# A change to a kernel

A Trainium2 kernel in raw Bass. Each change is traced through the code before it is run; then its result is given, and at the end why.

## The inputs

From the reference program:

~~~python
D_MODEL = 1024
BATCH = 1
SEQ = 256
DEPTH = 1
HEAD_DIM = 64
MIX_WIDTH = D_MODEL
WIDTH_A = MIX_WIDTH // 2
WIDTH_B = MIX_WIDTH - WIDTH_A
N_HEADS_A = WIDTH_A // HEAD_DIM
DIFF_V_DIM = 2 * HEAD_DIM
N_HEADS_B = WIDTH_B // DIFF_V_DIM
DILATED_PATTERNS = ((128, 1), (512, 4), (2048, 16))
D_FF = 2816
CONV_WIDTH = 3
NUM_BUCKETS = 32
MAX_DISTANCE = 2048
N_BIAS_HEADS = N_HEADS_A + N_HEADS_B
Q_BLOCK = 128
EPS = 1e-6
NEG = -1e30
PROJ_WIDTH = 3 * WIDTH_A + 2 * N_HEADS_B * 2 * HEAD_DIM + WIDTH_B
CTX_LEN = 256
GRID_W = 64
MIX_WIDTH_2 = D_MODEL
HY_WIDTH = MIX_WIDTH_2 // 2
HG_WIDTH = MIX_WIDTH_2 - HY_WIDTH
HG_HEADS = 4
HG_HEAD_DIM = HG_WIDTH // HG_HEADS
HY_ORDER = 2
HY_SHORT = 3
HY_BANDS = 16
HY_POS_DIM = 2 * HY_BANDS + 1
HY_FILTER_HIDDEN = 64
HY_DECAY_TARGET = 1e-2
HY_FAST_DECAY = 0.3
HY_SLOW_DECAY = 1.5
HY_WINDOW_SHIFT = 0.05
CHUNK = 64
N_EXPERTS = 16
CAPACITY_FACTOR = 2
EXPERT_FF = 2 * D_MODEL
IN_COLS = 3 * HY_WIDTH + 5 * HG_WIDTH
def setup_inputs(seed=0):
    out = dict(first_inputs(seed))
    for name, value in second_inputs(seed + 1).items():
        if name != "x":
            out[name + "_2"] = value
    return out
def setup_inputs(seed=0):
    import zlib
    import numpy as np
    out = dict(_drawn_inputs(seed))
    spreads = {}
    factors = {'norm1_g': 3.06,
     'q_norm_a': 7.298,
     'k_norm_a': 8.0,
     'q_norm_b': 6.647,
     'k_norm_b': 6.339,
     'lambda_k1': 7.873,
     'lambda_q2': 8.0,
     'lambda_k2': 8.0,
     'conv_b': 4.768,
     'ctx_2': 8.0,
     'c_ctx_2': 8.0,
     'ada_b_2': 3.243,
     'norm1_g_2': 3.586,
     'hy_conv_b_2': 8.0,
     'hy_freq1_2': 8.0,
     'hy_freq2_2': 8.0,
     'hy_norm_g_2': 6.25,
     'hg_lb_2': 8.0,
     'hg_norm_g_2': 8.0,
     'norm2_g_2': 6.467}
    for name, (base, spread) in spreads.items():
        noise = np.random.default_rng([zlib.crc32(name.encode()), seed]).standard_normal(out[name].shape)
        drawn = base * np.exp(spread * noise) if base else spread * noise
        out[name] = __import__('jax').numpy.asarray(drawn.astype(out[name].dtype))
    for name, factor in factors.items():
        out[name] = (out[name] * factor).astype(out[name].dtype)
    return out
~~~

## The kernel

This version passes the check below. Parts that the changes do not touch are left out, as marked.

~~~python
from contextlib import ExitStack
import numpy as np
import concourse.bass as bass
from concourse import mybir
F32 = mybir.dt.float32
U32 = mybir.dt.uint32
ACT = mybir.ActivationFunctionType
ALU = mybir.AluOpType
AX = mybir.AxisListType
P = 128
D = 1024
T = 256
TT = T // P
KT = D // P
# ... lines 15 to 19 left out
HG = 4
C = 512
# ... lines 22 to 52 left out
CHAINS = {
# ... lines 54 to 56 left out
    "hgrn_norm": ("hgrn_done", "o_sq", "o_inv", "o_rstd", "o_normed", "o_turned", "hgrn_ready"),
    "router": ("logits_part", "logits_copied", "logits_done", "row_inv", "row_rstd"),
# ... lines 59 to 69 left out
def units_of():
# ... lines 71 to 80 left out
    u += [("wout2", i) for i in range(4)]
    return u
def accumulators():
# ... lines 84 to 96 left out
    j += [("wout2", "dve")] * 4 + [("xnat", "act")] * 4
    return j
def constants():
# ... lines 100 to 130 left out
    deltas = np.abs(np.linspace(lo, hi, C, dtype=f))
# ... lines 132 to 134 left out
    return {"k_sel": sel, "k_sq0": sq0, "k_sq": sq.transpose(1, 0, 2), "k_oh": oh, "k_cnt": cnt.astype(f),
            "k_dft": dft, "k_z": z.T, "k_win": win.reshape(P, TT, C)}
# ... lines 137 to 163 left out
def filter_rows(v, z):
# ... lines 165 to 168 left out
    return sine, w3.reshape(64, 2, 2 * C).transpose(1, 0, 2).reshape(P, 2, C)
def two_blocks_kernel(nc, a, out):
# ... lines 171 to 184 left out
    unit_jobs = {"win", "wout", "wup", "win2", "wout2", "wdn"}
    ctx = ExitStack()
    with ctx:
        def sb(name, shape, dt=F32):
            return ctx.enter_context(nc.sbuf_tensor(name, shape, dt))
        class Sems(dict):
            def __missing__(self, name):
                if name in CHAIN_OF:
                    return self[CHAIN_OF[name]]
                if name in AGAIN:
                    return self[AGAIN[name][0]]
                self[name] = ctx.enter_context(nc.semaphore(name))
                return self[name]
        S = Sems()
        ring = sb("ring", [P, RING, 2048])
        tok = sb("tok", [P, 3, KT, T])
        hn, hc, hT = tok[:, 0, :, :], tok[:, 1, :, :], tok[:, 2, :, :]
        sq0 = sb("sq0", [P, NSQ])
        cols = sb("cols", [P, NCOLS])
        colA, colB = cols[:, O_A:O_B], cols[:, O_B:O_SEL]
        more = sb("more", [P, 4096])
        colC, colD = more[:, 0:NC_], more[:, NC_:NCONV]
        mod1 = sb("mod1", [P, 48])
        mod2 = sb("mod2", [P, 48, 2])
        gain = sb("gain", [P, 5, KT])
        small = sb("small", [P, 104])
        side = sb("side", [P, 3 * T + 8 * C])
        rs = side[:, 0:3 * T].rearrange("p (a t) -> p a t", a=3)
        HR, HI = (side[:, c0:c0 + 4 * C].rearrange("p (a b c) -> p a b c", a=2, b=2) for c0 in (3 * T, 3 * T + 4 * C))
        arena = sb("arena", [P, 96 * 256])
        def at(kb, *dims):
            n = 1
            for x in dims:
                n *= x
            v = arena[:, int(kb * 256):int(kb * 256) + n]
            if len(dims) == 1:
                return v
            names = "abcd"[:len(dims)]
            return v.rearrange("p (" + " ".join(names) + ") -> p " + " ".join(names),
                               **{names[i]: dims[i] for i in range(len(dims))})
        ident, ones, blk = sq0[:, SQ_ID:SQ_ID + P], sq0[:, SQ_ONE:SQ_ONE + P], sq0[:, SQ_BLK:SQ_BLK + P]
        places_of = sq0[:, SQ_COL:SQ_COL + CAP]
        xnat = at(0, TT, D)
        hf, hsd = at(16, TT, 4, C), at(32, 2, TT, 2, C)
        winw, w3w, sint = at(48, TT, C), at(52, 2, C), at(60, 4, T)
        biasW, cntW = at(68, 12, T + P), at(86, T + P)
        dftE, t12, ohw = at(88, 2, TT, P), at(92, 512), at(94, 512)
        sinew, relw = at(64, T + 3 * 64), at(66, 12)
        zw, w1w, w2w = sinew[0:33, 0:T], sinew[0:33, T:T + 64], sinew[0:64, T + 64:T + 192]
        lamw = HR[:, 0, 0, 0:4 * HD].rearrange("p (a b) -> p a b", a=4)
        skipw = HR[:, 1, :, :]
        habs = at(32, TT, 4, C)
        qk, vnat = at(0, 8, 2, T), at(52, TT, D)
        sS, sE, sC = at(24, 2, 2, T), at(28, 2, 2, T), at(32, 2, 2, T)
        pT, oT = at(38, 2, 4, P), at(42, KT, T)
        sqq, rq = at(68, 2, 512), at(72, 2, 512)
        sqh = [at(kb, 512) for kb in (68, 70, 72, 74, 64, 66, 48, 50)]
        hinv = (at(76, 512), at(16, 512))
        each, eachc = at(18, P), at(18.5, 2)
        modrA, modrB = at(60, 512), at(40, 512)
        awide, asum = (at(8, 2048), at(16, 2048), at(0, 2048)), at(82, 2048)
        cond1a, cond1b, cond2 = HI[:, 1, 1, 0:256].rearrange("p (k r) -> p k r", k=KT), at(94, KT, 32), at(92, KT, 32)
        rsc = at(95, T)
        aT, tconv = at(60, FT, T), at(0, 2, 4, T)
        masks, dft, unat = at(0, NL, P), at(16, 4, TT, P), at(24, TT, 3 * C)
        Y, y1, y2, znat, tcv = at(36, 2, TT, C), at(44, TT, C), at(48, TT, C), at(52, TT, C), at(56, 2, 2, T)
        qT, gateT, fT, U, vx, ksum = at(60, HG, T), at(64, HG, T), at(68, 2, HG, T), at(76, 2, TT, C), at(92, TT, C), at(88, HG, T)
# ... lines 252 to 259 stand in the diff
        xrow, rowcol, ge = Hf[:, 256:512], Hf[:, 1024:1056], Hf[:, 512:768].rearrange("p (t n) -> p t n", t=TT)
        yTh = Hf[:, 0:1024].rearrange("p (h t) -> p h t", h=HG)
        sA = actv = Hf[:, 1024:1536]
        ys, hTe = actv, If[:, 512:1024].rearrange("p (c t) -> p c t", c=4)
        dg = If[:, 0:1024].rearrange("p (k n) -> p k n", k=KT)
        rws, rwg, rw = (If[:, c0:c0 + 256].rearrange("p (k e) -> p k e", k=KT) for c0 in (1024, 1280, 1536))
        gn4 = If[:, 1024:1280].rearrange("p (t r c) -> p t r c", t=TT, r=4)
        g2b = If[:, 1280:1792]
        aff, lg = (If[:, c0:c0 + 32].rearrange("p (t e) -> p t e", t=TT) for c0 in (1792, 1888))
        ohx, bsb, rr = If[:, 1824:1888].rearrange("p (t c) -> p t c", t=TT), If[:, 1920:1936], If[:, 1936:1940]
        m8 = If[0:NE, 1984:1992]
        rmx, rsm, fs, fr = If[:, 1992:1994], If[:, 1994:1996], If[:, 1996:2000], If[:, 2000:2002]
        outw = hT[:, :, :].rearrange("p a b -> p (a b)").rearrange("p (t d) -> p t d", t=TT)
        L = ctx.enter_context(nc.psum_tensor("L", [P, 4, 512], F32))
        X = ctx.enter_context(nc.psum_tensor("X", [P, 4, 512], F32))
        PTB = L[:, 0, :]
        PVB = L[:, 1, 0:P]
        def mod_turned(g):
            return L[:, 3, :] if g in (1, 2) else X[:, 3, :]
        def mod_cols(g, x):
            return mod_turned(g).rearrange("p (h c r) -> p c h r", h=4, c=4)[:, :, :, x]
        def by_group(v):
            return v.rearrange("p (c h) -> p c h", h=4)
        PICKB, TURNB, GATEB = X[:, 3, 0:T], X[:, 3, T:2 * T], X[:, 3, 0:T]
        LOGB, BIASB = X[:, 0, 0:64].rearrange("p (t e) -> p t e", t=TT), X[:, 2, 0:NE]
        MODROWS = [("ada", i) for i in range(24)] + [("ada2", i) for i in range(24)]
        def mod_rows(g):
            if g == 0:
                return X[:, 1, :], HI[:, 1, 0, :]
            return (L[:, 2, :], modrA) if g < 3 else (X[:, 1, :], modrB)
        csil = small[:, 0:8]
        csil2 = small[:, 8:24].rearrange("p (k c) -> p k c", c=2)
        qgain = small[:, 24:28]
        subg = small[:, 28:29]
        neglam = small[:, 29:30]
        mx, nmx = small[:, 32:36], small[:, 36:40]
        zs, rz = small[:, 40:44], small[:, 44:48]
        lamr = small[0:1, 48:52]
        frs = small[:, 52:56]
        o4, o4b = small[:, 56:64], small[:, 64:72]
        hys, hyr = small[:, 72:74], small[:, 74:76]
        gainP, shiftP = small[:, 32:40], small[:, 40:48]
        gainH, shiftH = small[:, 0:8], small[:, 8:16]
        gain_of, shift_of = (v.rearrange("p (x q) -> p x q", x=2).unsqueeze(3).broadcast_to([P, 2, 4, CAP]) for v in (gainP, shiftP))
        idle = small[:, 100:101]
        bnd = colB[:, B_LB:B_LB + 16]
        lbc, omc, ksc, nksc = small[:, 92:100], bnd[:, 8:16], small[:, 76:84], small[:, 84:92]
        sels = cols[:, O_SEL:O_SEL + 25]
        sele = sels[:, 8:25]
        def ctx_bank(e):
            return X[:, 2 * (e % 2), :]
        block = ctx.enter_context(nc.Block())
        def reached(eng, step):
            chain = CHAIN_OF[step]
            eng.wait_ge(S[chain], CHAINS[chain].index(step) + 1)
        def again(eng, name, n):
            eng.wait_ge(S[name], AGAIN[name][1] + n)
        UPS = [(i, g) for i in range(FT // 2) for g in range(2)]
        NUP = len(UPS)
        upin = at(32, 4, 4, P)
        upsum = (at(24, 4, 4, P), at(50, 4, 4, P), at(42, 4, 4, P))
        upkept = (at(58, T), at(59, T), at(90, T))
        uppart = at(91, T)
        def up_weights(n, m, k):
            i, g = UPS[n]
            w = slot(upos[("wup", i + g * (FT // 2))]).rearrange("p (k n) -> p k n", k=KT)
            return w[:, 4 * k:4 * k + 4, m * P:m * P + P]
        def up_bank(n, m, t):
            return L[:, pos["wup"][n] % 4, m * T + t * P:m * T + t * P + P]
        def up_landed(eng, n):
            i, g = UPS[n]
            landed(eng, upos[("wup", i + g * (FT // 2))])
        FIRST = (4 - len(units)) % RING
        def slot(n):
# ... lines 334 to 341 stand in the diff
        def mslot(g, u):
            u = 0 if g == NPAIR else u % 2
            return PAIR[g % NPAIR][:, u * 2048:u * 2048 + 2048]
        def pair_landed(eng, g):
            eng.wait_ge(S[f"pair{g % NPAIR}_landed"], 16 * (g // NPAIR + 1))
        def paired_rows(v, k):
            return v[:, 256 * (k // 2):256 * (k // 2) + 256].rearrange("p (m x) -> p x m", x=2)[:, k % 2, :]
        def landed(eng, n):
            eng.wait_ge(S[f"slot{n % RING}_landed"], 16 * (n // RING + 1))
        def out_of_bank(eng, name, i=0):
            who, n = emptied[pos[name][i]]
            eng.wait_ge(S["lin_emptied_by_" + who], n)
        XB = [L[:, pos["xnat"][n] % 4, :] for n in range(4)]
        def lin_free(pe, j):
            if j >= 4:
                who, n = emptied[j - 4]
                pe.wait_ge(S["lin_emptied_by_" + who], n)
        UNIT_SRC = {"ada": "w_ada", "ada2": "ada_w_2", "win": "w_in", "wout": "w_out", "wup": "w_up",
                    "win2": "w_in_2", "cin": "w_in_2", "wout2": "w_out_2"}
        def quarters(v, m):
            return v.rearrange("p h t -> p (h t)").rearrange("p (b q m) -> p b q m", q=4, m=m)
        def parity(v, x):
            return v.rearrange("p (j s) -> p s j", s=2)[:, x, :]
        @block.sync
        def _(sp):
            w13 = [a[w].rearrange("l e (j p x) n -> (l e) j p (x n)", j=4, x=2) for w in ("exp_w1_2", "exp_w3_2")]
            w2 = a["exp_w2_2"].rearrange("l e (j p x) n -> (l e) j p (x n)", j=4, x=4)
            NP13 = 8
            def expert_pair(g):
                e, q = g // NQ, g % NQ
                w, j = (w13[q % 2], q // 2) if q < NP13 else (w2, q - NP13)
                if g < LASTG:
                    sp.dma_start(PAIR[g % NPAIR], w[e, j, :, :]).then_inc(S[f"pair{g % NPAIR}_landed"], 16)
                    return
                sp.dma_start(mslot(g, 0), w[e, j, :, 0:2048]).then_inc(S[f"pair{g % NPAIR}_landed"], 16)
                for c in range(2):
                    sp.dma_start(mslot(g, 1)[:, c * D:c * D + D], w[e, j, :, 2048 + c * D:2048 + c * D + D]).then_inc(S[f"last_half{c}_landed"], 16)
            sp.dma_start(xnat[:, :, :], a["x"].rearrange("b (t p) d -> p (b t) d", p=P)).then_inc(S["x_landed"], 16)
            for n, (kind, i) in enumerate(units):
                if n >= RING:
                    sp.wait_ge(S["unit_done"], n - RING + 1)
                if kind == "wdn":
                    src = a["w_down"].rearrange("l (k p) n -> p (l k) n", p=P)[:, 2 * i:2 * i + 2, :]
                    dst = slot(n).rearrange("p (k n) -> p k n", k=2)
                elif kind in ("ada", "ada2"):
                    q, k = i // KT, i % KT
                    src = a[UNIT_SRC[kind]][0, k * P:k * P + P, 2048 * q:2048 * q + 2048]
                    dst = slot(n)
                else:
                    src = a[UNIT_SRC[kind]][i, :, :]
                    dst = slot(n)
                sp.dma_start(dst, src).then_inc(S[f"slot{n % RING}_landed"], 16)
                if n == upos[("wdn", 1)] + RING:
                    sp.wait_ge(S["ffn_act"], FT // 2)
                    expert_pair(0)
                if n == 16:
                    out_of_bank(sp, "rel")
                    sp.dma_start(rel_dram, t12[0:12, :].unsqueeze(1).broadcast_to([12, P, 512])).then_inc(S["rel_stored"], 16)
            sp.wait_ge(S["y_nat"], 1)
            expert_pair(1)
            sp.wait_ge(S["hynat_done"], 6)
            expert_pair(2)
            sp.wait_ge(S["unit_done"], upos[("win2", WIN2[13])] + 1)
            expert_pair(3)
            sp.wait_ge(S["gram_done"], NG)
            expert_pair(4)
            sp.wait_ge(S["pairs_ready"], NG - 1)
# ... lines 409 to 421 stand in the diff
            sp.wait_ge(S["gate_rows"], 1)
            reached(sp, "places_turned")
            for c in range(2):
                sp.dma_start(EARLY[c], w13[0][1, 0, :, c * D:c * D + D]).then_inc(S["early_landed"], 16)
            sp.wait_ge(S["expert_unit_done"], 1)
            sp.dma_start(mslot(NPAIR, 1), w13[0][1, 0, :, 2048:4096]).then_inc(S[f"pair{NPAIR % NPAIR}_landed"], 16)
            for g in range(NPAIR + 1, NE * NQ):
                sp.wait_ge(S["expert_unit_done"], 2 * (g - NPAIR + 1))
                expert_pair(g)
            sp.wait_ge(S["expert_unit_done"], 2 * (LASTG + 1 - NPAIR + 1))
            sp.dma_start(fgb, bass.AP(tensor=a["final_g_2"].tensor, offset=0, ap=[[0, P], [1, D]])).then_inc(S["final_g_landed"], 16)
            for t in range(TT):
                for n in range(2):
                    sp.wait_ge(S["out_ready"], 2 * t + n + 1)
                    sp.dma_start(out[0, t * P:t * P + P, n * 512:n * 512 + 512], outw[:, t, n * 512:n * 512 + 512]).then_inc(S["out_stored"], 16)
            sp.wait_ge(S["out_stored"], 32 * TT)
        @block.gpsimd
        def _(pool):
            def load(dst, src, name):
                pool.dma_start(dst, src).then_inc(S[name], 16)
            load(relw[0:32, :], a["rel_bias"], "small_landed")
            load(ohw[0:32, :], a["k_oh"], "small_landed")
            for i, name in enumerate(("lambda_q1", "lambda_k1", "lambda_q2", "lambda_k2")):
                load(lamw[0:1, i, :], a[name], "small_landed")
            load(skipw[0:1, :, :], a["hy_bias_2"], "small_landed")
            pool.wait_ge(S["slot7_landed"], 16)
            load(hc[:, :, :], a["p_ctx"], "ctx_landed")
            load(dftE[:, :, :, :], a["k_dft"][:, 0:2, :, :], "dftE_landed")
            load(cntW[:, :], a["k_cnt"], "counts_landed")
            reached(pool, "filt_abs")
            G = nc.gpsimd.tensor_tensor
            G(habs[:, 0, :, :], habs[:, 0, :, :], habs[:, 1, :, :], ALU.add).then_inc(S["filt_summed"], 1)
            pool.wait_ge(S["filt_summed"], 1)
            G(habs[:, 1, 0:2, :], habs[:, 0, 0:4:2, :], habs[:, 0, 1:4:2, :], ALU.add).then_inc(S["filt_summed"], 1)
            pool.wait_ge(S["rel_stored"], 16)
            pool.wait_ge(S["cond_ready"], 1)
            nc.gpsimd.tensor_copy(cond1b, csil.unsqueeze(2).broadcast_to([P, KT, 32])).then_inc(S["cond_repeated"], 1)
            nc.gpsimd.tensor_copy(cond2.rearrange("p k (r c) -> p k r c", c=2), csil2.unsqueeze(2).broadcast_to([P, KT, 16, 2])
                                  ).then_inc(S["cond_repeated"], 1)
            pool.wait_ge(S["scores_done"], 16)
            def ada_load(j):
                if j == 2:
                    pool.wait_ge(S["ffn_act"], FT // 2)
                if j >= 3:
                    pool.wait_ge(S["ada_summed"], j - 2)
                q, k = SUMMED[j] // KT, SUMMED[j] % KT
                pool.dma_start(awide[j % 3], a["ada_w_2"][0, k * P:k * P + P, 2048 * q:2048 * q + 2048]).then_inc(S[f"ada{j % 3}_landed"], 16)
            def up_sums(n):
                w, v = upsum[n % 3], lambda m, k: up_weights(n, m, k)
                up_landed(pool, n)
                if n >= 3:
                    again(pool, "up_second", n - 2)
                G(w[:, 0, :, :], v(1, 0), v(1, 1), ALU.add).then_inc(S["up_sums"], 1)
                again(pool, "up_sums", 3 * n + 1)
                G(w[:, 1, :, :], w[:, 0, :, :], v(0, 0), ALU.subtract).then_inc(S["up_sums"], 1)
                again(pool, "up_sums", 3 * n + 2)
                G(w[:, 3, :, :], v(0, 1), w[:, 1, :, :], ALU.subtract).then_inc(S["up_sums"], 1)
            ada_load(0)
            ada_load(1)
            pool.wait_ge(S["o_copied"], 16)
            for n in range(NUP):
                if n == 1:
                    again(pool, "up_inputs", 2)
                up_sums(n)
            for j in range(2, len(SUMMED)):
                ada_load(j)
# ... lines 488 to 519 left out
        def _(act):
# ... lines 521 to 526 left out
            load(more[:, 0:NCONV], a["p_conv"], "filter_landed")
            load(w3w[:, :, :], a["p_third"], "filter_landed")
            load(winw[:, :, :], a["k_win"], "filter_landed")
            def squares(last_job):
                for i in range(4):
                    out_of_bank(act, last_job, i)
                    A(hn[:, 2 * i:2 * i + 2, :], hT[:, 2 * i:2 * i + 2, :], ACT.Square).then_inc(S["norm_squares"], 1)
# ... lines 534 to 555 left out
            for k in range(KT):
                act.wait_ge(S["norm_scaled"], k + 1)
                A(hn[:, k, :], hn[:, k, :], ACT.Identity, bias=mod1[:, k:k + 1]).then_inc(S["norm_ready"], 1)
            def filters_abs():
                reached(act, "filt_windowed")
                A(at(32, TT * 4 * C), at(16, TT * 4 * C), ACT.Abs).then_inc(S["filt_abs"], 1)
# ... lines 562 to 610 left out
            def context_squares(i):
                act.wait_ge(S["unit_done"], upos[("win", 11)] + 1)
                act.wait_ge(S["ctx_landed"], 16)
                sq = A(hn[:, 2 * i:2 * i + 2, :], hc[:, 2 * i:2 * i + 2, :], ACT.Square)
# ... lines 615 to 656 left out
            def norm_act(tag, last_job, shift):
# ... lines 658 to 660 left out
                for k in range(KT):
                    act.wait_ge(S["norm_scaled"], NORMS.index(tag) * KT + k + 1)
                    A(hn[:, k, :], hn[:, k, :], ACT.Identity, bias=shift(k)).then_inc(S["norm_ready"], 1)
# ... lines 664 to 680 left out
            for s_ in range(NUP + 3):
# ... lines 682 to 687 left out
                if s_ >= 4 and s_ % 2 == 0:
# ... lines 689 to 691 left out
                    if 5 <= i < 9:
                        for k in (2 * i - 10, 2 * i - 9):
                            act.wait_ge(S["ctx_scaled"], k + 1)
                            A(hc[:, k, :], hc[:, k, :], ACT.Identity, bias=mod2[:, k, 1:2]).then_inc(S["ctx_ready"], 1)
# ... lines 696 to 703 left out
            for c in range(6):
# ... lines 705 to 707 left out
                if c < 4:
                    d = c // 2
                    forgotten(ctx_bank(c), fC, d, c % 2, "ctx_emptied", c + 1)
                    for h in (2 * (c % 2), 2 * (c % 2) + 1):
                        kept(uC[:, d, h, :], fC[:, d, h, :], HG * d + h)
                        last = decayed(fC[:, d, h, :], HG * d + h)
# ... lines 714 to 747 left out
            def forget(i):
                d = i // 2
                forgotten(unit_out("f", i), fT, d, i % 2, "lin_emptied_by_act", emptied[pos["f"][i]][1])
                for h in (2 * (i % 2), 2 * (i % 2) + 1) if i < 3 else (2,):
                    for x in range(2):
                        kept(parity((uA[0] if x == d else uB)[:, h, :], x), parity(fT[:, d, h, :], x), HG * d + h)
                        last = decayed(parity(fT[:, d, h, :], x), HG * d + h)
# ... lines 755 to 776 left out
            for i in range(2):
                A(vx[:, :, 256 * i:256 * i + 256], unit_out("i", i).rearrange("p (t c) -> p t c", t=TT),
                  ACT.Copy).then_inc(S["lin_emptied_by_act"], 1)
                if i == 0:
                    act.wait_ge(S["gram_done"], NG)
                    for t in range(TT):
                        A(AT[:, t, :, (1 - t) * P:(1 - t) * P + P], X[:, GRAM_BANK[NG - 1] + t, :].rearrange("p (h t) -> p h t", h=HG),
# ... lines 784 to 786 left out
            reached(act, "hgrn_done")
            A(osq[:, :, :].rearrange("p a b -> p (a b)"), X[:, 0:2, :].rearrange("p a b -> p (a b)"), ACT.Square).then_inc(S["o_sq"], 1)
# ... lines 789 to 791 left out
            for i in range(4):
                out_of_bank(act, "wout2", i)
                A(xsq[:, 2 * i:2 * i + 2, :], hT[:, 2 * i:2 * i + 2, :], ACT.Square).then_inc(S["row_squares"], 1)
# ... lines 795 to 800 left out
            for n in range(4):
                act.wait_ge(S["nat_done"], n + 1)
                A(x2[:, n // 2, (n % 2) * 512:(n % 2) * 512 + 512], XB[n], ACT.Copy, scale=rr[:, n // 2:n // 2 + 1]).then_inc(S["lin_emptied_by_act"], 1)
# ... lines 804 to 826 left out
        def _(dve):
# ... lines 828 to 884 left out
            for k in range(KT):
                done(V.scalar_tensor_tensor(hn[:, k, :], hT[:, k, :], gain[:, 0, k:k + 1], rs[:, 2, :], ALU.mult, ALU.mult), "norm_scaled")
            window(4)
            def invert_sums():
                for o in range(2):
                    dve.wait_ge(S["l1_done"], o + 1)
                    inv = at(60 + 2 * o, C)
# ... lines 892 to 894 left out
            def normalise_filters():
                for o in range(2):
                    inv = at(60 + 2 * o, C)
# ... lines 898 to 910 left out
            def unmask_bias():
                dve.wait_ge(S["bias_landed"], 16)
                dve.wait_ge(S["counts_landed"], 16)
                link(V.tensor_scalar(at(62, T + P), cntW[:, :], 0.5, -1.0, ALU.is_lt, ALU.mult))
                for h in range(NHA):
                    last = V.scalar_tensor_tensor(biasW[:, h, :], at(62, T + P), 1e30, biasW[:, h, :], ALU.mult, ALU.add)
# ... lines 917 to 927 left out
                    done(V.tensor_tensor(h[:, o, 1, :], e_, o_, ALU.subtract), "lin_emptied_by_dve")
# ... lines 929 to 1005 left out
                dve.wait_ge(S["pv_done"], p + 1)
                done(V.tensor_copy(oT[:, (4 if isb else 0) + x, t * P:t * P + P], PVB), "o_copied")
            def first_mods(g):
                dve.wait_ge(S["mod_cols_done"], g + 1)
                c0 = 16 * g
                done(V.tensor_tensor(by_group(mod1[:, c0:c0 + 16]), mod_cols(g, 0), by_group(colA[:, A_BADA + c0:A_BADA + c0 + 16]), ALU.add), "mods_ready")
            pair_max(0)
            pair_max(1)
            for p in range(18):
                if p < 16:
                    pair_inverse(p)
                if p + 2 < 16:
                    pair_max(p + 2)
                if p >= 2:
                    pair_out(p - 2)
                if p == 11:
                    first_mods(1)
            first_mods(2)
            dve.wait_ge(S["mods_ready"], 2)
            done(V.scalar_tensor_tensor(gain[:, 1, :], mod1[:, 32:40], 1.0, colA[:, A_G2:A_G2 + 8], ALU.add, ALU.mult), "mods_ready")
            dve.wait_ge(S["mods_ready"], 3)
            reached(dve, "ctx_sq")
            done(V.tensor_reduce(rs[:, 0, :], hn.rearrange("p k t -> p t k"), AX.X, ALU.add), "ctx_part")
            def flat(v):
                return v.rearrange("p a b -> p (a b)")
            def second_mods(q):
                dve.wait_ge(S["mod_cols_done"], q + 4)
                for x in range(2):
                    last = V.tensor_tensor(by_group(mod2[:, 16 * q:16 * q + 16, x]), mod_cols(q + 3, x),
                                           by_group(colB[:, B_ADA + 16 * q:B_ADA + 16 * q + 16]), ALU.add)
                last.then_inc(S["second_mods"], 1)
                dve.wait_ge(S["second_mods"], q + 1)
                if q == 0:
                    V.scalar_tensor_tensor(gain[:, 2, :], mod2[:, 8:16, 0], 1.0, colB[:, B_G1:B_G1 + 8], ALU.add, ALU.mult)
                    link(V.scalar_tensor_tensor(gain[:, 3, :], mod2[:, 8:16, 1], 1.0, colB[:, B_G1:B_G1 + 8], ALU.add, ALU.mult))
                if q == 2:
                    V.tensor_copy(shiftH.rearrange("p (h j) -> p h j", h=2), mod2[:, 24:32, 0].rearrange("p (j h) -> p h j", h=2))
                    link(V.scalar_tensor_tensor(gain[:, 4, :], mod2[:, 32:40, 0], 1.0, colB[:, B_G2:B_G2 + 8], ALU.add, ALU.mult))
                    done(V.tensor_copy(gainH.rearrange("p (h j) -> p h j", h=2), gain[:, 4, :].rearrange("p (j h) -> p h j", h=2)), "last_gain")
            for g in range(2):
                dve.wait_ge(S["sub_sum"], g + 1)
                link(V.tensor_scalar(rq[:, g, :], X[:, g, :], 1.0 / P, EPS, ALU.mult, ALU.add))
                done(V.reciprocal(rq[:, g, :], rq[:, g, :]), "sub_inv")
            for g in range(2):
                dve.wait_ge(S["sub_rstd"], g + 1)
                o_ = oT[:, 4 + 2 * g:6 + 2 * g, :].rearrange("p a b -> p (a b)")
                done(V.scalar_tensor_tensor(o_, o_, subg, rq[:, g, :], ALU.mult, ALU.mult), "sub_ready")
            reached(dve, "ctx_sum")
            link(V.tensor_scalar(rs[:, 0, :], X[:, 2, 0:T], 1.0 / D, EPS, ALU.mult, ALU.add))
            done(V.reciprocal(rs[:, 1, :], rs[:, 0, :]), "ctx_inv")
            def norm_partial(kind, i):
                if i in (1, 2):
                    dve.wait_ge(S["norm_squares"], (4 if kind == "wout" else 8) + i + 1)
                    last = V.tensor_tensor(hn[:, 0:2, :], hn[:, 0:2, :], hn[:, 2 * i:2 * i + 2, :], ALU.add)
                    link(last)
                if i == 2:
                    done(V.tensor_tensor(hn[:, 0, :], hn[:, 0, :], hn[:, 1, :], ALU.add), "norm_partial")
            def residual(kind, gate):
                for i in range(4):
                    j = pos[kind][i]
                    if kind == "wdn":
                        dve.wait_ge(S["down_done"] if i < 3 else S["unit_done"], i + 1 if i < 3 else upos[("wdn", FT // 2 - 1)] + 1)
                    else:
                        dve.wait_ge(S["unit_done"], upos[(kind, i)] + 1)
                    for m in range(2):
                        k = 2 * i + m
                        last = V.scalar_tensor_tensor(hT[:, k, :], L[:, j % 4, m * T:m * T + T], gate(k), hT[:, k, :],
                                                      ALU.mult, ALU.add)
                    done(last, "lin_emptied_by_dve")
                    norm_partial(kind, i)
                out_of_bank(dve, kind, 3)
            residual("wout", lambda k: mod1[:, 16 + k:17 + k])
            def norm_dve(tag, g):
                dve.wait_ge(S["norm_sum"], NORMS.index(tag) + 1)
                link(V.tensor_scalar(rs[:, 0, :], X[:, 0, 0:T], 1.0 / D, EPS, ALU.mult, ALU.add))
                done(V.reciprocal(rs[:, 1, :], rs[:, 0, :]), "norm_inverse")
                dve.wait_ge(S["norm_root"], NORMS.index(tag) + 1)
                for k in range(KT):
                    done(V.scalar_tensor_tensor(hn[:, k, :], hT[:, k, :], gain[:, g, k:k + 1], rs[:, 2, :], ALU.mult, ALU.mult), "norm_scaled")
            norm_dve("n2", 1)
            def ada_sum(j):
                k = SUMMED[j] % KT
                dve.wait_ge(S[f"ada{j % 3}_landed"], 16 * (j // 3 + 1) + (AGAIN["ada2_landed"][1] if j % 3 == 2 else 0))
                if j:
                    dve.wait_ge(S["ada_summed"], j)
                if k == 0 and j:
                    dve.wait_ge(S["ada_folded"], 1)
                c_ = csil2[:, k, 0:1]
                if k == 0:
                    done(V.tensor_scalar(asum, awide[j % 3], c_, None, ALU.mult), "ada_summed")
                else:
                    done(V.scalar_tensor_tensor(asum, awide[j % 3], c_, asum, ALU.mult, ALU.add), "ada_summed")
            def up_inputs():
                B = lambda k, t: hn[:, 4 * k:4 * k + 4, t * P:t * P + P]
                dve.wait_ge(S["norm_ready"], KT + 4)
                done(V.tensor_tensor(upin[:, 0, :, :], B(0, 1), B(0, 0), ALU.subtract), "up_inputs")
                dve.wait_ge(S["norm_ready"], 2 * KT)
                again(dve, "up_inputs", 1)
                done(V.tensor_tensor(upin[:, 1, :, :], B(1, 1), upin[:, 0, :, :], ALU.subtract), "up_inputs")
                done(V.tensor_tensor(upin[:, 2, :, :], B(1, 1), B(0, 1), ALU.subtract), "up_inputs")
                again(dve, "up_inputs", 2)
                done(V.tensor_tensor(upin[:, 3, :, :], B(1, 0), upin[:, 1, :, :], ALU.subtract), "up_inputs")
            def up_sum3(n):
                up_landed(dve, n)
                if n >= 3:
                    again(dve, "up_third", n - 2)
                else:
                    dve.wait_ge(S["unit_done"], upos[("wout", 3)] + 1)
                done(V.tensor_tensor(upsum[n % 3][:, 2, :, :], up_weights(n, 0, 0), up_weights(n, 1, 0), ALU.subtract), "up_sum3")
            def up_top(n):
                again(dve, "up_copied", n + 1)
                done(V.tensor_tensor(up_bank(n, 0, 0), up_bank(n, 0, 0), upkept[n % 3][:, 0:P], ALU.add), "up_top")
            def up_right(n):
                again(dve, "up_second", n + 1)
                v = uppart[:, (n % 2) * P:(n % 2) * P + P]
                link(V.tensor_tensor(v, up_bank(n, 1, 0), upkept[n % 3][:, P:T], ALU.add))
                done(V.tensor_tensor(up_bank(n, 0, 1), up_bank(n, 0, 1), v, ALU.add), "up_right")
            def up_corner(n):
                again(dve, "up_third", n + 1)
                done(V.tensor_tensor(up_bank(n, 1, 1), up_bank(n, 1, 0), upkept[n % 3][:, P:T], ALU.add), "up_corner")
            def taps(n):
                i, g = UPS[n]
                j = pos["wup"][n]
                dve.wait_ge(S["tap1"], 2 * n + 2)
                for m in range(2):
                    c = 2 * (i + g * (FT // 2)) + m
                    o_ = tconv[:, i % 2, 2 * g + m, :]
                    u_ = L[:, j % 4, m * T:m * T + T]
                    last = V.scalar_tensor_tensor(o_[:, 1:T], u_[:, 0:T - 1], colC[:, C_W0 + c:C_W0 + c + 1], o_[:, 1:T], ALU.mult, ALU.add)
                link(last)
                for m in range(2):
                    c = 2 * (i + g * (FT // 2)) + m
                    o_ = tconv[:, i % 2, 2 * g + m, :]
                    u_ = L[:, j % 4, m * T:m * T + T]
                    last = V.scalar_tensor_tensor(o_[:, 0:T - 1], u_[:, 1:T], colD[:, D_W2 + c:D_W2 + c + 1], o_[:, 0:T - 1], ALU.mult, ALU.add)
                done(last, "lin_emptied_by_dve")
            def gated(i):
                dve.wait_ge(S["gate_silu"], i + 1)
                done(V.tensor_tensor(aT[:, 2 * i:2 * i + 2, :], tconv[:, i % 2, 2:4, :], tconv[:, i % 2, 0:2, :], ALU.mult), "ffn_act")
                if 5 <= i < 9:
                    for k in (2 * i - 10, 2 * i - 9):
                        done(V.scalar_tensor_tensor(hc[:, k, :], hc[:, k, :], gain[:, 3, k:k + 1], rsc[:, :], ALU.mult, ALU.mult), "ctx_scaled")
# ... lines 1148 to 1168 left out
            def climb(m, f, k, q=None):
                def half(v, d, x):
                    return blocks(flat(v[:, d, :, :]), m)[:, :, x, :]
                def product(d, x):
                    return blocks(flat(f[:, d, :, :]), m)[:, :, x, 0:1].broadcast_to([P, HG * T // (2 * m), m])
# ... lines 1174 to 1203 left out
            def spectra(o):
# ... lines 1205 to 1218 left out
                V.tensor_tensor(y2[0:1, :, :], U[0:1, 1, :, :], h0.unsqueeze(1).broadcast_to([1, 2, C]), ALU.mult)
# ... lines 1220 to 1229 left out
            def gated(o, dst, name):
                dve.wait_ge(S["idft_done"], o + 1)
                out_of_bank(dve, "hynat", 3 if o == 0 else 5)
                done(V.tensor_tensor(dst[:, :, :], X[:, 0:2, :], unat[:, :, C + C * o:2 * C + C * o], ALU.mult), name)
            def gather(n):
# ... lines 1235 to 1237 left out
                for t in range(TT):
                    a_ = AT[:, t, :, t * P:t * P + P]
                    x_ = X[:, GRAM_BANK[n] + t, :].rearrange("p (h t) -> p h t", h=HG)
                    if n == 0:
                        last = V.tensor_copy(a_, x_)
                    else:
                        last = V.copy_predicated(a_, masks[:, n - 1, :].bitcast(U32).unsqueeze(1).broadcast_to([P, HG, P]), x_)
                done(last, "pairs_ready")
            def level(n):
# ... lines 1247 to 1251 left out
                for to, x, by, y in ((then, 0, fwd, 1), (then, 3, bwd, 2), (other, 1, bwd, 0), (other, 2, fwd, 3)):
                    if x == 1:
                        dve.wait_ge(S["middle_copied"], n)
                    last = V.tensor_tensor(to[:, :, x, :], now[:, :, x, :], by[:, :, y, 0:1].broadcast_to([P, HG * T // (4 * m), m]), ALU.mult)
# ... lines 1256 to 1268 left out
            c_ = 2 * HG - 1
            for x in range(2):
                f_ = parity(fT[:, 1, HG - 1, :], x)
                V.tensor_scalar(parity((uA[0] if x == 1 else uB)[:, HG - 1, :], x), f_, nksc[:, c_:c_ + 1], ksc[:, c_:c_ + 1], ALU.mult, ALU.add)
# ... lines 1273 to 1286 left out
            gated(1, ynat, "y_nat")
# ... lines 1288 to 1295 left out
            for t in range(TT):
                last = V.tensor_tensor_reduce(ysq[:, t, :], ynat[:, t, :], ynat[:, t, :], 1.0, 0.0, ALU.mult, ALU.add, hys[:, t:t + 1])
            link(last)
            link(V.tensor_scalar(hyr, hys, 1.0 / C, EPS, ALU.mult, ALU.add))
            done(V.reciprocal(hyr, hyr), "hy_inv")
            reached(dve, "hy_rstd")
            for t in range(TT):
                last = V.tensor_scalar(ynat[:, t, :], ynat[:, t, :], hyr[:, t:t + 1], None, ALU.mult)
            done(last, "y_normed")
            reached(dve, "y_turned")
            for c in range(HG):
# ... lines 1307 to 1311 left out
            link(V.tensor_reduce(o4, osq[:, :, :].rearrange("p t (h v) -> p (t h) v", h=HG), AX.X, ALU.add))
# ... lines 1313 to 1315 left out
            done(V.tensor_tensor(onat[:, :, :].rearrange("p t (h v) -> p (t h) v", h=HG), X[:, 0:2, :].rearrange("p t (h v) -> p (t h) v", h=HG),
                                 o4.unsqueeze(2).broadcast_to([P, TT * HG, P]), ALU.mult), "o_normed")
            reached(dve, "o_turned")
            for h in range(HG):
                last = V.scalar_tensor_tensor(yTg[:, h, :], X[:, 2 + h // 2, (h % 2) * T:(h % 2) * T + T], colB[:, B_GN:B_GN + 1],
# ... lines 1321 to 1326 left out
            residual("wout2", lambda k: mod2[:, 16 + k, 0:1])
            dve.wait_ge(S["bias_done"], 1)
            done(V.tensor_copy(bsb, BIASB), "bias_copied")
            reached(dve, "logits_part")
# ... lines 1331 to 1406 left out
        def _(pe):
# ... lines 1408 to 1428 left out
            def sum_squares():
                for k in range(KT):
                    if k % 2 == 0:
                        pe.wait_ge(S["norm_squares"], k // 2 + 1)
                    last = MM(X[:, 0, 0:T], ones, hn[:, k, :], start=(k == 0), stop=(k == KT - 1))
                last.then_inc(S["norm_sum"], 1)
            def sum_partial(n):
                pe.wait_ge(S["norm_partial"], n)
                pe.wait_ge(S["norm_squares"], 4 * n + 4)
                for k in (0, KT - 2, KT - 1):
                    last = MM(X[:, 0, 0:T], ones, hn[:, k, :], start=(k == 0), stop=(k == KT - 1))
                last.then_inc(S["norm_sum"], 1)
            def normed(n):
                waited = []
                def tile(k):
# ... lines 1444 to 1446 left out
                    return hn[:, k, :]
# ... lines 1448 to 1495 left out
            def features(kind, i, j, src):
                n = upos[(kind, i)]
# ... lines 1498 to 1504 left out
            def tokens(kind, i, j, src, t):
                n = upos[(kind, i)]
# ... lines 1507 to 1540 left out
            for i in range(12):
                if i in (4, 5, 10, 11):
                    tokens("win", i, pos["win"][i], hn, 0)
# ... lines 1544 to 1547 left out
                    tokens("win", i, pos["win"][i], hn, 1)
# ... lines 1549 to 1584 left out
            def pv(p):
# ... lines 1586 to 1589 left out
                if isb:
                    for kt in range(TT):
                        last = MM(PVB, vnat[:, kt, C + x * P:C + x * P + P], pT[:, b, kt, :], start=(kt == 0), stop=(kt == 1), skip_group_check=True)
# ... lines 1593 to 1683 left out
            def ctx_half(c, x):
# ... lines 1685 to 1690 left out
                for k in range(KT):
                    wk, hk = (w[:, k, x * P:x * P + P], hc[:, k, :]) if c < 4 else (hc[:, k, x * P:x * P + P], w[:, k, :])
# ... lines 1693 to 1723 left out
            def ctx_keys_turned():
                pe.wait_ge(S["ctx_keys"], 1)
                for n in range(4):
                    bank = ctx_free(6 + n)
                    for h in range(HG):
                        last = nc.tensor.transpose(bank[:, h * P:h * P + P], uC[:, n // 2, h, (n % 2) * P:(n % 2) * P + P], ident)
                    last.then_inc(S["ctx_turned"], 1)
            def ctx_state(d):
                if d == 0:
                    pe.wait_ge(S["ctx_emptied"], 10)
                for h in range(HG):
# ... lines 1735 to 1777 left out
            def half(name, i, x):
# ... lines 1779 to 1784 left out
                for k in range(KT):
                    if name == "i":
                        wk, hk = hn[:, k, x * P:x * P + P], w[:, k, :]
# ... lines 1788 to 1813 left out
            def crossed(h, t, m):
                v = vT[:, 0, h, t * P:t * P + P]
                return bass.AP(tensor=v.tensor, offset=v.offset, ap=[list(v.ap[0]), [2 * m, P // (2 * m)], [HG * T + m, 2], [1, m]])
            def gram(n):
# ... lines 1818 to 1824 left out
                for t in range(TT):
                    for h in range(HG):
# ... lines 1827 to 1846 left out
            forward_dft(0, lambda t: unat[:, t, 0:C])
# ... lines 1848 to 1877 left out
            for c in range(HG):
                for t in range(TT):
                    last = nc.tensor.transpose(X[:, 2 + c // 2, (c % 2) * T + t * P:(c % 2) * T + t * P + P], ynat[:, t, c * P:c * P + P], ident)
# ... lines 1881 to 1884 left out
            for t in range(TT):
                for h in range(HG):
# ... lines 1887 to 1891 left out
            last.then_inc(S["hgrn_done"], 1)
            def wout2_part(i, ks):
                n, j = upos[("wout2", i)], pos["wout2"][i]
# ... lines 1895 to 1897 left out
                for m in range(2):
                    for k in ks:
                        last = MM(L[:, j % 4, m * T:m * T + T], w[:, k, m * P:m * P + P], yTh[:, k, :] if k < HG else yTg[:, k - HG, :],
# ... lines 1901 to 1904 left out
            for i in range(4):
                wout2_part(i, range(HG))
                if i == 2:
                    reached(pe, "o_normed")
                    for h in range(HG):
                        for t in range(TT):
                            last = nc.tensor.transpose(X[:, 2 + h // 2, (h % 2) * T + t * P:(h % 2) * T + t * P + P], onat[:, t, h * P:h * P + P], ident)
                    last.then_inc(S["o_turned"], 1)
            reached(pe, "hgrn_ready")
            def router_part(i):
                out_of_bank(pe, "wout2", i)
# ... lines 1916 to 1920 left out
                for x in range(2):
                    last = quarter(2 + x, rowcol, xsq[:, 2 * i + x, :])
                if i == 3:
                    last.then_inc(S["router"], 1)
            def token_major(n):
                lin_free(pe, pos["xnat"][n])
                out_of_bank(pe, "wout2", 2 * (n % 2) + 1)
# ... lines 1928 to 1932 left out
            wout2_part(0, range(HG, KT))
            MM(BIASB, ones, bsb, start=True, stop=True).then_inc(S["bias_done"], 1)
            pe.wait_ge(S["row_column"], 2)
            for i in range(1, 4):
                wout2_part(i, range(HG, KT))
# ... lines 1938 to 1964 left out
            def expert_pick(e):
                for t in range(TT):
                    for q in range(4):
                        last = MM(PICKB[CAP * q:CAP * q + CAP, :], ohx[:, t, :], x2[:, t, T * q:T * q + T], start=(t == 0), stop=(t == TT - 1),
# ... lines 1969 to 2047 left out
def kernel(**inputs):
# ... lines 2049 to 2061 left out
    for name, value in list((n, inputs[n]) for n in INPUTS if n not in COLUMN_INPUTS + LAID_INPUTS) + laid:
        v = _np.ascontiguousarray(value)
        arrays[f"in_{name}_dram"] = v
        args[name] = nc.dram_tensor(f"in_{name}_dram", v.shape, _mybir.dt.from_np(v.dtype), kind="ExternalInput").ap()
    out = nc.dram_tensor("out_0_dram", (1, T, D), F32, kind="ExternalOutput").ap()
# ... lines 2067 to 2069 left out
~~~

## The check

Each version is built for the chip and then run in the instruction-level simulator with its race detector on. The run must end, and the outputs must be finite and agree with the reference within bounds. A version can fail by a data race, a semaphore race, a deadlock, NaN or inf, wrong values, a read of memory that it has not written, or a refusal by the build. The simulator fills memory that was never written with NaN and refuses most reads of bytes that still belong to an earlier tile. The race detector takes semaphore waits and drains, with what follows from them, as order. Queue order serves between TensorE's matmuls and transposes, except in the row-tile case below; on another engine it does not order a compute instruction's write after an earlier compute instruction's read, whatever the distance. It also counts as data races, when nothing orders them, two engines on one PSUM bank and 32-partition quadrant, reads included; two matmuls from different row tiles of one tiling mode into one bank and quadrant; and two Pool instructions in which different Q7 cores both read or both write the same 16 partitions, the cores being counted from each operand's start partition. A wait on an engine's compute instruction covers its earlier compute instructions. Most reads of SBUF or PSUM bytes last written under another tensor's name are refused, padding included.

## Change 1, to the kernel above

~~~diff
--- before.py
+++ after.py
@@ -252,8 +252,8 @@
         fC, uC, kC, vC = at(24, 2, HG, T), at(32, 2, HG, T), at(44, 2, TT, C), at(52, TT, C)
         uA, uB, Sst, AT = [at(4, HG, T), at(20, HG, T)], at(8, HG, T), at(84, 2, HG, P), at(76, TT, HG, T)
         vT = hc.rearrange("p (d h) t -> p d h t", d=2)
-        ynat, ysq, osq, onat, yTg = at(88, TT, C), at(68, TT, C), at(68, TT, C), at(72, TT, C), at(88, HG, T)
-        xsq, x2 = at(80, KT, T), hn.rearrange("p k t -> p (k t)").rearrange("p (t d) -> p t d", t=TT)
+        ynat, ysq, osq, onat, yTg = at(88, TT, C), at(68, TT, C), at(68, TT, C), at(72, TT, C), hc[:, 0:HG, :]
+        xsq, x2 = hn, hn.rearrange("p k t -> p (k t)").rearrange("p (t d) -> p t d", t=TT)
         Hf, If = side[:, 3 * T:3 * T + 4 * C], side[:, 3 * T + 4 * C:3 * T + 8 * C]
         EARLY = (side[:, 0:1024], side[:, 3 * T + 3 * C:3 * T + 5 * C])
         xe = Hf[:, 768:1024].rearrange("p (x q c) -> p x q c", x=2, q=4)
@@ -334,8 +334,8 @@
             return ring[:, (n + FIRST) % RING, :]
         def two_slots(s_):
             return ring[:, s_:s_ + 2, :].rearrange("p a b -> p (a b)")
-        PAIR = (more[:, :], at(32, 4096), at(48, 4096), two_slots(4), at(16, 4096), at(0, 4096), two_slots(6), at(64, 4096), two_slots(0), two_slots(2),
-                at(80, 4096), tok[:, 1:3, :, :].rearrange("p a k t -> p (a k t)"))
+        PAIR = (more[:, :], at(32, 4096), at(48, 4096), two_slots(4), at(16, 4096), at(0, 4096), two_slots(6), at(80, 4096), at(64, 4096), two_slots(0),
+                two_slots(2), tok[:, 1:3, :, :].rearrange("p a k t -> p (a k t)"))
         NQ = EU // 2
         LASTG = NE * NQ - 1
         fgb = PAIR[(LASTG + 1) % NPAIR][:, 0:D]
@@ -409,13 +409,13 @@
             expert_pair(5)
             sp.wait_ge(S["unit_done"], upos[("win2", WIN2[15])] + 1)
             expert_pair(6)
+            reached(sp, "hgrn_done")
+            expert_pair(7)
             reached(sp, "hgrn_ready")
-            expert_pair(7)
+            expert_pair(8)
             sp.wait_ge(S["unit_done"], upos[("wout2", 1)] + 1)
-            expert_pair(8)
+            expert_pair(9)
             sp.wait_ge(S["unit_done"], upos[("wout2", 3)] + 1)
-            expert_pair(9)
-            reached(sp, "logits_part")
             expert_pair(10)
             sp.wait_ge(S["nat_done"], 4)
             expert_pair(11)
~~~

### Trace

1. The diff, hunk by hunk.
 - Views: `yTg` moves from `at(88, HG, T)` to `hc[:, 0:HG, :]`, and `xsq` from `at(80, KT, T)` to `hn`, which `x2` already aliases.
 - `PAIR`: `at(80, 4096)` moves from index 10 to 7. `at(64)`, `two_slots(0)` and `two_slots(2)` become 8, 9 and 10.
 - SP: pair 7 is issued after `hgrn_done`, 8 after `hgrn_ready`, 9 after `wout2` 1, and 10 after `wout2` 3. The wait on `logits_part` goes.

2. Pair 7 covers 80 to 96 KiB: the upper half of `AT` (76–84), `Sst` (84–88), `ynat` (88–92) and `vx` (92–96). The PE transposes `ynat` before the hgrn matmuls, whose last one increments `hgrn_done`. The Trainium skill states that matmuls complete in program order, so those PE reads are finished. DVE's last write of `ynat` is `y_normed`, which precedes the transposes along the chain. The later buffers `osq` (68–72) and `onat` (72–76) lie outside. Both former users of 80–92 in the tail, `xsq` and `yTg`, have moved. The printed lines close this.

3. Pair 8 covers 64 to 80, holding `gateT`, `osq`, `onat` and part of `AT`. It had index 7 and waited on `hgrn_ready`; it still does. Pair 9 is ring slots 0 and 1 with the wait for `wout2` 1, and pair 10 is slots 2 and 3 with the wait for `wout2` 3; both keep their former waits. `logits_part` had protected `xsq` at 80–88, which no longer lives there. With 8 pairs from w13 and 4 from w2, NQ is 12, so `(LASTG + 1) % NPAIR` is 192 % 12 = 0 and `fgb` stays in `more`. Each index has its own landed semaphore; no count shifts.

4. `yTg` in `hc` is [128, 4, 256], the same shape, 4-byte and SBUF. It overlays `vT[:, 0]`, read by `crossed` in the gram matmuls. DVE writes `yTg` after `reached(dve, "o_turned")`, a later PE increment, so those reads are over. Its readers are `wout2_part(i, range(HG, KT))`, after `hgrn_ready`. Pair 11 overwrites `hc` only after `nat_done` 4. The lines placing the token-major calls are partly left out, but the old `hT` half of pair 11 already rests on that wait, and each `token_major` waits for `out_of_bank(pe, "wout2", 2 * (n % 2) + 1)`; so part 3's bank has been emptied and the `yTg` reads are done. Closed.

5. `xsq` and `x2` now share bytes. Quarter n of `x2` is flat columns 512n to 512n+511, exactly `xsq[:, 2n:2n+2]`. ScalarE's copy uses `rr` as scale, and the router chain is `logits_done`, `row_inv`, `row_rstd`, after the `i == 3` increment of `router_part`. The squares are therefore consumed before scaling factors exist. This hazard closes on that chain.

6. Who else touches `hn` while `xsq` is live? Act does, for i = 0: `out_of_bank(act, "wout2", 0)`, then Square into `hn[:, 0:2, :]`. DVE runs `residual("wout2", ...)`, whose loop ends with `done(last, "lin_emptied_by_dve")` and then `norm_partial(kind, i)`. That function has no guard on kind. For "wout2" at i = 1 it waits `norm_squares` at 8 + 1 + 1 = 10, and at i = 2 at 11. Three rounds of four squares (initial, wout, wdn) give 12, so both waits are met long before. They do not concern `row_squares`, which the new writes increment.

7. By trips. i = 0: DVE empties bank 0; Act may square into `hn[:, 0:2]`; DVE does no partial. i = 1: DVE empties bank 1, then executes `V.tensor_tensor(hn[:, 0:2, :], hn[:, 0:2, :], hn[:, 2:4, :], ALU.add)`. Act's Square into `hn[:, 0:2]` waited only for the first emptying, and its Square into `hn[:, 2:4]` waits only for the second, which DVE signals before the add. Nothing orders either pair. i = 2 repeats it with `hn[:, 4:6]` and then adds row 1 into row 0. i = 3 does nothing. Before the change these sums fell on dead `hn`, with `xsq` safely at 80 KiB.

8. Could a wait elsewhere order them? On DVE between the emptying and the add there is only the `norm_squares` wait; Act's printed loop has only `out_of_bank`. A redefinition of `norm_partial` or `residual` in left-out lines cannot be excluded, but the printed definitions are the ones in force.

9. Weighing: the pair moves and `yTg` close. The unordered ScalarE and VectorE accesses to `hn` exist on every schedule, ahead of the router result. Rows 0 and 1 of the squares may also be summed twice, so wrong row norms would follow, but the detector should meet the race first. Forecast: a data race on `hn` in the `wout2` residual.

Verdict before the run: it fails with a data race (chance of passing: 25 in 100).

### Result

The version failed with a data race.

~~~text
RaceCondition: Single-core race (core 0)
READ(tok) without proper synchronization with prior op WRITE(tok) which is Activation instruction #350, but this READ is only synchronized with Activation instructions through #348.
Prior Instruction I-1603 : ACT Activation wait:S[lin_emptied_by_dve]>=59 out=[dt.float32@tok_set:[[6144, 128], [1, 512]]] in=[dt.float32@tok_set+4096:[[6144, 128], [1, 512]], 0, 1, 0] func=ActivationFunctionType.Square  update:S[row_squares]++1
Current Instruction I-2955 : DVE TensorTensor wait:S[norm_squares]>=10 out=[dt.float32@tok_set:[[6144, 128], [1, 512]]] in=[dt.float32@tok_set:[[6144, 128], [1, 512]], dt.float32@tok_set+512:[[6144, 128], [1, 512]]] op=AluOpType.add  update:S[dve_own]++1
~~~

## Trying a fix

Step 7, trip i = 1: I-2955, waiting only on `norm_squares` 10, reads `tok` offset 0, where I-1603 writes the first `xsq` squares. The `wout2` residual must skip `norm_partial`; ordering its adds would still corrupt the squares.

~~~diff
--- before.py
+++ after.py
@@ -1073,5 +1073,6 @@
                                                       ALU.mult, ALU.add)
                     done(last, "lin_emptied_by_dve")
-                    norm_partial(kind, i)
+                    if kind != "wout2":
+                        norm_partial(kind, i)
                 out_of_bank(dve, kind, 3)
             residual("wout", lambda k: mod1[:, 16 + k:17 + k])
~~~

With the guard, VectorE leaves `hn` alone during the `wout2` residual, so rows 0 and 1 keep plain squares for the router. The `wout` and `wdn` sums are unchanged. The third `norm_partial` increment disappears; a left-out wait or a reused semaphore that counts it would deadlock, though the printed `sum_partial` seems to need only two. A hidden overlap in the moved pair 7 is the smaller risk, so a pass is likely. Chance of passing: 85 in 100.

The patched version passed the check.

The pass confirms that the guard removes the race and that the run needs no third `norm_partial` increment; the patched version was not run on a chip. It cures the fault, adds no order and keeps the whole change; only sums with no use are lost. One claim is too wide: "ordering its adds would still corrupt the squares". Adds held back until the router's matmuls had read the squares would not spoil them.

## Why change 1 failed

The rule behind the message: when two engines touch the same bytes and one of them writes, the two accesses must be ordered, one way or the other. The skill pages likewise say that engines run in parallel and synchronize only through semaphores. Before the change `xsq` stood at `at(80, KT, T)`, and separate bytes protected it. A chip could give wrong results: the add can alter squares that the router matmuls read, or write over them (not run on a chip).

The trace in hindsight. The forecast of the trace was right, and steps 6 and 7 decided it. One claim is false. Step 9 says "Rows 0 and 1 of the squares may also be summed twice". If all adds came after the squares and before the router's reads, row 0 would still count once; rows 1, 2 and 4 would count twice, rows 3 and 5 three times. That outcome was not run, and the patched version lacks those adds.

The doubt in step 8 about left-out redefinitions is settled by the message. Step 5 rested on chain names with the router's lines partly left out, and step 4 on left-out token-major calls. Step 2 overstates with "The printed lines close this", since lines of the hgrn matmuls are left out. The pass of the patched version supports all three in the simulator.

To carry over. When a buffer is moved onto bytes believed dead, list every helper that still reads or writes them during the new lifetime, including a shared helper called for all kinds whose result is no longer used. Drop it where it has no use; otherwise check that it is ordered against the new accesses and leaves the values that the new readers need.
